# A change to a kernel

A Trainium2 kernel in raw Bass. Each change is traced through the code before it is run; then its result is given, and at the end why.

## The inputs

From the reference program:

~~~python
D_MODEL = 1024
BATCH = 1
SEQ = 2048
DEPTH = 1
F32 = jnp.float32
EPS = 1e-6
N_MEM = 256
D_MIX = D_MODEL
D_A = D_MIX // 4
D_B = D_MIX // 4
D_C = D_MIX // 4
D_D = D_MIX - D_A - D_B - D_C
HG_HEADS = 4
HG_DK = D_A // HG_HEADS
HG_DV = D_A // HG_HEADS
HG_CHUNK = 64
LRU_BLOCKS = 4
LRU_BW = D_B // LRU_BLOCKS
LRU_CONV = 4
LRU_C = 8.0
S5_GROUP = 16
S5_GROUPS = D_C // S5_GROUP
S5_STATE = 64
RW_HEADS = 4
RW_HD = D_D // RW_HEADS
RW_DECAY_LORA = 32
RW_A_LORA = 32
RW_G_LORA = 64
RW_LN_EPS = 64e-5
P_D = 3 * D_D + RW_DECAY_LORA + RW_A_LORA + RW_G_LORA
XA_HEADS = 4
XA_HD = D_MODEL // XA_HEADS
D_FF = 2816
FFN_CONV = 3
IN_SIZES = (D_A, D_A, D_A, D_A, D_B, D_B, D_C, P_D)
P_IN = sum(IN_SIZES)
IN_SPLITS = tuple(int(v) for v in np.cumsum(IN_SIZES)[:-1])
RW_SPLITS = tuple(int(v) for v in np.cumsum((D_D, D_D, D_D, RW_DECAY_LORA, RW_A_LORA, RW_G_LORA))[:-1])
kernel_name = 'hymba_style_hgrn2_rglru_s5_rwkv7_hybrid'
~~~

The reference program's inputs, by name, type and shape:

~~~text
x: float32 [1, 2048, 1024]
mem: float32 [1, 256, 1024]
lb_param: float32 [1, 256]
mix_norm: float32 [1, 1024]
w_in: float32 [1, 1024, 2688]
w_out: float32 [1, 1024, 1024]
hg_norm: float32 [1, 256]
lru_conv_w: float32 [1, 4, 256]
lru_conv_b: float32 [1, 256]
lru_wa: float32 [1, 4, 64, 64]
lru_ba: float32 [1, 4, 64]
lru_wx: float32 [1, 4, 64, 64]
lru_bx: float32 [1, 4, 64]
lru_lam: float32 [1, 4, 64]
lru_norm: float32 [1, 256]
s5_a_re: float32 [1, 16, 64]
s5_a_im: float32 [1, 16, 64]
s5_log_dt: float32 [1, 16]
s5_b_re: float32 [1, 16, 64, 16]
s5_b_im: float32 [1, 16, 64, 16]
s5_c_re: float32 [1, 16, 16, 64]
s5_c_im: float32 [1, 16, 16, 64]
s5_d: float32 [1, 256]
s5_w_glu: float32 [1, 256, 256]
s5_b_glu: float32 [1, 256]
s5_norm: float32 [1, 256]
rw_mu: float32 [1, 896]
rw_w0: float32 [1, 256]
rw_w_up: float32 [1, 32, 256]
rw_a0: float32 [1, 256]
rw_a_up: float32 [1, 32, 256]
rw_g_up: float32 [1, 64, 256]
rw_k_k: float32 [1, 256]
rw_k_a: float32 [1, 256]
rw_r_k: float32 [1, 4, 64]
rw_ln_g: float32 [1, 256]
rw_ln_b: float32 [1, 256]
xa_norm: float32 [1, 1024]
xa_mem_norm: float32 [1, 1024]
xa_wq: float32 [1, 1024, 1024]
xa_wkv: float32 [1, 1024, 2048]
xa_wo: float32 [1, 1024, 1024]
ffn_norm: float32 [1, 1024]
ffn_w_up: float32 [1, 1024, 5632]
ffn_conv_w: float32 [1, 3, 5632]
ffn_conv_b: float32 [1, 5632]
ffn_w_down: float32 [1, 2816, 1024]
final_norm: float32 [1024]
~~~

## The kernel

This version passes the check below. Parts that the changes do not touch are left out, as marked.

~~~python
from contextlib import ExitStack
import concourse.bass as bass
import numpy as np
from concourse import mybir
F32 = mybir.dt.float32
F32R = mybir.dt.float32r
I32 = mybir.dt.int32
ALU = mybir.AluOpType
ACT = mybir.ActivationFunctionType
AX_X = mybir.AxisListType.X
P = 128
SEQ, D_MODEL, N_MEM = 2048, 1024, 256
KT = D_MODEL // P
G2 = 2
TB = 512
NB = SEQ // TB
TC = 128
NCH = SEQ // TC
CB = TB // TC
# ... lines 20 to 22 left out
LRU_TAPS = 4
HD = 64
# ... lines 25 to 37 left out
    def __init__(self, sem, n=1, unit=1, seed=0):
        self.sem, self.n, self.unit, self.seed = sem, n, unit, seed
    def at(self, p, k=None, back=0):
        k = self.n if k is None else k + 1
        return self.sem, p * (self.n * self.unit) + ((self.seed - back) * self.n + k) * self.unit
# ... lines 43 to 45 left out
    def __init__(self, engine, sem, p=0, n=0):
        self.engine, self.sem, self.p, self.n, self.k = engine, sem, p, n, 0
    def done(self, instruction, signal=None, k=0):
# ... lines 49 to 57 left out
def load_constants(nc, ctx, mixers, D):
# ... lines 59 to 69 left out
    C = {"prm": prm, "ident": cst[:, 0:P], "headones": cst[:, P:2 * P], "ones": cst[:, 2 * P:3 * P], "reset": cst[:, 3 * P:],
# ... lines 71 to 96 left out
        own.done(act.activation(d[5], d[5], ACT.Exp, scale=-1.0))
        own.done(act.activation(d[5], d[5], ACT.Ln, bias=1.0))
# ... lines 99 to 117 left out
    I = {"space": ctx.enter_context(nc.sbuf_tensor("scan_in", [P, SCAN_IN], F32))}
    at = 0
# ... lines 120 to 133 left out
    at = bass.ds(n, 1)
# ... lines 135 to 138 left out
    at = bass.ds(n, 1)
    for name in ("va", "vd"):
        sp.dma_start(I[name, u], D[name][at].rearrange("a p b -> (a p) b")).then_inc(I["v_loaded", u].sem, 16)
def project_and_prepare(nc, ctx, D, C, I):
    with ExitStack() as mem:
# ... lines 144 to 147 left out
        def sig(name, n=1, unit=1, seed=0):
            return Signal(nc.alloc_semaphore(name), n, unit, seed)
# ... lines 150 to 161 left out
        T = {n: sb("t_" + n, [P, G2, TB]) for n in (
            "by", "f", "q", "ag", "e", "k", "csig", "a", "kk", "b", "kp", "dg", "bonus", "sq", "inv",
# ... lines 164 to 166 left out
        dz = T["inv"][:, 0]
# ... lines 168 to 187 left out
        tok_done, tok_out = sig("across_done", CB), sig("across_out", CB)
# ... lines 189 to 213 left out
        def _(sp):
# ... lines 215 to 258 left out
            def store_late(p, n):
                if n == 5:
                    sp.wait_ge(*tok_out.at(p))
# ... lines 262 to 276 left out
            def store_last(p):
# ... lines 278 to 296 left out
                sp.wait_ge(*tok_out.at(p))
# ... lines 298 to 348 left out
        def _(pe):
# ... lines 350 to 359 left out
            def run(p, has_next):
# ... lines 361 to 369 left out
                def small_products(n):
# ... lines 371 to 373 left out
                    if n in (6, 7):
                        t = n - 6
                        for part, rows in enumerate((slice(0, 32), slice(32, 64))):
                            for_act(2 * t + part, C["lora"][rows, 2 * part + t], z[rows, 0, 1:])
# ... lines 378 to 408 left out
                def proj_bank_free(n):
# ... lines 410 to 413 left out
                    elif p:
                        pe.wait_ge(*tok_out.at(p - 1))
# ... lines 416 to 456 left out
        def _(act):
# ... lines 458 to 462 left out
            def high_tokens(p):
                for k in range(KT):
# ... lines 465 to 467 left out
                    act.activation(hn[0][:, k], x_turned[:, k], ACT.Copy).then_inc(hn_high.sem, 1)
# ... lines 469 to 472 left out
            def high(p, n):
                act.wait_ge(*w_in[n % WR].at(p, n // WR))
                act.activation(w_high[:, n % WR], w_ring[:, n % WR], ACT.Copy).then_inc(w_high_ready.sem, 1)
# ... lines 476 to 479 left out
            def run(p, has_next):
# ... lines 481 to 494 left out
                def take(n, dst, func=ACT.Copy):
# ... lines 496 to 505 left out
                def root_b():
                    act.wait_ge(*vaux_out.at(p, 6))
                    own.done(act.activation(T["inv"][:, 0], T["inv"][:, 0], ACT.Sqrt), b_root)
# ... lines 509 to 528 left out
                for t in range(G2):
                    take_small(4 + t, T["dg"][:, t], ACT.Copy)
# ... lines 531 to 536 left out
                own.done(act.activation(T["inv"][:], T["inv"][:], ACT.Sqrt), ss_root)
# ... lines 538 to 551 left out
                own.done(act.activation(T["inv"][:], T["inv"][:], ACT.Exp, scale=-1.0))
# ... lines 553 to 556 left out
                for t in range(G2):
                    last = act.activation(T["inv"][:, t], T["inv"][:, t], ACT.Ln, bias=1.0, scale=C["lb"][:, t:t + 1])
                own.done(last, lb_log)
# ... lines 560 to 571 left out
                for t in range(G2):
                    last = act.activation(T["k"][:, t], T["k"][:, t], ACT.Copy, scale=C["one_minus_lb"][:, t:t + 1])
                own.done(last, k_ready)
# ... lines 575 to 580 left out
                for j in range(CB):
                    act.wait_ge(*tok_done.at(p, j))
                    own.done(act.activation(tok[:, j], tok_bank[j], ACT.Copy), tok_out, j)
# ... lines 584 to 597 left out
        def _(dve):
# ... lines 599 to 623 left out
            def run(p, has_next):
# ... lines 625 to 636 left out
                def convolve(t):
                    dve.wait_ge(*proj_out.at(p, 7 + t))
                    xc = T["xc"][:, t]
                    last = LRU_TAPS - 1
                    own.done(dve.tensor_scalar(xc, bx[:, t, last:last + TB], col(f"lru_conv_w{last}", t), col("lru_conv_b", t),
                                               ALU.mult, ALU.add))
                    for tap in range(last):
# ... lines 644 to 659 left out
                for t in range(G2):
                    dve.wait_ge(*vaux_done.at(p, 2 + t))
                    own.done(dve.tensor_scalar(T["inv"][:, t], aux_v[:], 1e-24, None, ALU.max), vaux_out, 2 + t)
                for t in range(G2):
                    k = z[:, 1 + t, 1:]
                    dve.wait_ge(*ss_root.at(p))
                    own.done(dve.reciprocal(T["inv"][:, t], T["inv"][:, t]))
                    own.done(dve.scalar_tensor_tensor(T["kk"][:, t], k, col("rw_k_k", t), T["inv"][:, t], ALU.mult, ALU.mult))
# ... lines 668 to 676 left out
                for t in range(G2):
                    dve.wait_ge(*proj_out.at(p, 11 + t))
                    own.done(dve.tensor_scalar(T["inv"][:, t], T["f"][:, t], -40.0, None, ALU.max),
# ... lines 680 to 689 left out
                for t in range(G2):
                    own.done(dve.tensor_tensor(T["e"][:, t], T["e"][:, t], T["inv"][:, t], ALU.add))
# ... lines 692 to 700 left out
                for t in range(G2):
                    dve.wait_ge(*th_ready.at(p, t))
                    own.done(dve.tensor_tensor(T["inv"][:, t], T["decay"][:, t], T["decay"][:, t], ALU.mult))
                    own.done(dve.scalar_tensor_tensor(T["gr"][:, t], T["inv"][:, t], 1.0, T["gr"][:, t], ALU.add, ALU.mult),
# ... lines 705 to 719 left out
                own.done(dve.tensor_scalar(T["inv"][:, 0], aux_v[:], 1.0 / (G2 * P), EPS, ALU.mult, ALU.add), vaux_out, 6)
                dve.wait_ge(*b_root.at(p))
                own.done(dve.reciprocal(T["inv"][:, 0], T["inv"][:, 0]))
                for t in range(G2):
                    own.done(dve.scalar_tensor_tensor(T["h"][:, t], T["h"][:, t], col("lru_norm", t), T["inv"][:, 0],
# ... lines 725 to 739 left out
    S = {n: sb("s5_" + n, shape) for n, shape in (
        ("raw", [P, 3, NG]), ("sign", [P, 2]), ("b_in", [P, 2, NG, GC]), ("c_in", [P, 2, NG, GC]), ("d_skip", [P, NG]),
        ("re", [P, L + 1, NG]), ("im", [P, L + 1, NG]), ("sre", [P, L + 1, NG]), ("sim", [P, L + 1, NG]), ("simb", [P, L + 1, NG]),
        ("b_bar", [P, 2, NG, GC]), ("b_pad", [P, NG, 3, GC]), ("c_pad", [P, NG, 2 * L, GC]), ("w_p", [P, NG, L, GC]),
        ("step_pow", [P, 2, 2, NG]), ("coef", [P, S5_STEPS, NG, 2]), ("corner", [P, P]), ("tmp", [P, NG, GC]), ("u_sub", [P, 2, L * NG * GC]), ("u_grouped", [P, 2, L * NG * GC]))}
# ... lines 745 to 767 left out
def s5_zeros(dve, me, S5):
    re, im = S5["re"], S5["im"]
    for x in (S5["b_pad"][:], S5["c_pad"][:, :, 0:S5_BLOCK - 1], re[:, 0], im[:, 0]):
        last = dve.memset(x, 0.0)
    me.done(last)
# ... lines 773 to 784 left out
def s5_step_power(dve, me, S5, n):
# ... lines 786 to 790 left out
    for half in range(2):
        r = slice(half * S5_STATE, (half + 1) * S5_STATE)
        dve.tensor_copy(c[r, :, half], parts[n][0][r])
        last = dve.tensor_scalar(c[r, :, 1 - half], parts[n][1][r], sign[r, 1:2], None, ALU.mult)
    me.done(last)
# ... lines 796 to 833 left out
def scan_chunks(nc, ctx, D, C, S5, I):
    with ExitStack() as mem:
# ... lines 836 to 839 left out
        def sig(name, n=1, unit=1, seed=0):
            return Signal(nc.alloc_semaphore(name), n, unit, seed)
        H = G2 * 2
        NL = len(LEVELS)
        NI = NL - 2
# ... lines 845 to 852 left out
        kc = [sb(f"kc{u}", [P, G2, TC]) for u in range(2)]
        small = [sb(f"small{u}", [P, 6, G2]) for u in range(2)]
        grow = sb("grow", [P, G2])
        scores_d = [sb(f"scores_d{u}", [P, 3, H, TC]) for u in range(2)]
        diag_a = sb("diag_a", [P, H, HD])
        scores_a = [sb(f"scores_a{u}", [P, H, TC]) for u in range(2)]
        low = sb("low", [P, H, HD])
        corner_d = [sb(f"corner_d{u}", [P, H, HD]) for u in range(2)]
        first = sb("first_off", [P, H, HD])
        off = sb("off", [P, NI, H, HD])
        invs = sb("invs", [P, 2, 2, G2, HD])
        w = sb("w", [P, 2, G2, HD])
        corner_y = sb("corner_y", [P, H, HD])
        inv = [sb(f"inv{u}", [P, H, TC]) for u in range(2)]
        bk_tok = [sb(f"bk_tok{u}", [P, 2, G2, TC]) for u in range(2)]
        kc_tok = [sb(f"kc_tok{u}", [P, G2, TC]) for u in range(2)]
        rhs = sb("rhs", [P, H, HD])
        sa = sb("sa", [P, H, HD])
        state_a = [sb(f"state_a{u}", [P, G2, HD]) for u in range(2)]
        state_d = [sb(f"state_d{u}", [P, G2, HD]) for u in range(2)]
        grown_a = sb("grown_a", [P, G2, HD])
        grown_d = sb("grown_d", [P, G2, HD])
        oy = [sb(f"oy{u}", [P, 2, G2, TC]) for u in range(2)]
        ps_t = bank("ps_t", [P, 2, TB])
        ps_k = bank("ps_k", [P, 2, TB])
        ps_g = bank("ps_g", [P, 2, TB])
        ps_q = bank("ps_q", [P, 2, TB])
        ident, level_mask, pair_mask = C["ident"], C["level_mask"], C["pair_mask"]
        eye = level_mask[:, NI + 1:NI + 2]
        Q, K, CUM, R, KP, KK, B = range(len(SCAN) - 1)
        BR, KPK, KPR = range(3)
        loaded, v_loaded = ([I[name, u] for u in range(2)] for name in ("loaded", "v_loaded"))
        mids, exp_d, kr_ready = (sig(n) for n in ("mids", "exp_d", "kr_ready"))
        exponents, exp_a, halves_ready = sig("exponents", 2), sig("exp_a", 2), sig("halves_ready")
        exp_qk, qk_ready = sig("exp_qk"), sig("qk_ready")
        t_done, low_out, corner_out = sig("t_done"), sig("low_out"), sig("corner_out")
        first_inv, off_ready = sig("first_inv"), sig("off_ready", NI)
# ... lines 890 to 896 stand in the diff
        diag_out = sig("diag_out", 1, 1, 1)
        rhs_done, rhs_ready, sa_done, sa_ready, ds_done = (sig(n) for n in (
            "rhs_done", "rhs_ready", "sa_done", "sa_ready", "ds_done"))
        states, out_done, oy_out = sig("states", 1, 1, 2), sig("out_done", 1, 1, 2), sig("oy_out", 1, 1, 2)
        stored = [sig(f"oy_stored{u}", 1, 16, 1) for u in range(2)]
        own = {n: sig("s2_own_" + n).sem for n in ("dve_a", "dve_b", "start", "s5", "s5_act")}
        s5_loaded, s5_tables, u_in = sig("s5_loaded", 2, 16), sig("s5_tables", 4, 16), sig("u_in", 1, 16)
        decay_arg, dt_done, angle, sines = sig("decay_arg"), sig("dt_done"), sig("angle"), sig("sines")
        block = mem.enter_context(nc.Block())
        LAST = NCH - 1
        def rows(q):
            return slice(q * HD, (q + 1) * HD)
        def slot(q, t):
            return q * G2 + t
        def head(q, t):
            return slice((t * 2 + q) * HD, (t * 2 + q + 1) * HD)
        def heads(mask, n):
            return mask.broadcast_to([P, H, n])
        def iterations(run):
            run(-1, -1, 1, 3, False)
            for i in range(NCH):
                run(i, i // 2, i % 2, min(3, LAST - i), True)
        @block.sync
        def _(sp):
            for s in stored:
                s.seed_by(sp)
            def run(i, k, u, steps, has_b):
                if steps > 0 and i > 0:
                    sp.wait_ge(*out_done.at(i + 1, back=2))
                    load_values(sp, D, I, i + 1, 1 - u)
                if steps > 2:
                    sp.wait_ge(*raw_used.at(i + 1))
                    load_chunk(sp, D, I, i + 3, 1 - u)
                if has_b:
                    sp.wait_ge(*oy_out.at(i))
                    sp.dma_start(D["oy"][bass.ds(i, 1)].rearrange("a p k t n -> (a p) k t n"), oy[u][:]).then_inc(stored[u].sem, 16)
            for name in ("raw", "sign"):
# ... lines 934 to 942 left out
        def _(pool):
# ... lines 944 to 947 left out
            def prepare(p, k, u):
                pool.wait_ge(*loaded[u].at(k))
                q, kk, cum = feats[u][:, Q], feats[u][:, K], feats[u][:, CUM]
                for part in PARTS:
                    for m in part:
# ... lines 953 to 956 left out
                        last = pool.tensor_tensor(x1, c1, middle, ALU.subtract)
                    last.then_inc(exponents.sem, 1)
                for n, part in enumerate(PARTS):
                    pool.wait_ge(*exp_a.at(p, n))
                    for m in part:
# ... lines 962 to 964 left out
                        last = pool.tensor_tensor(x1, x1, q1, ALU.mult)
                last.then_inc(halves_ready.sem, 1)
            def run(i, k, u, steps, has_b):
                if steps > 0:
                    n = i + 1
                    pool.wait_ge(*low_out.at(n))
                    pool.wait_ge(*inv_out.at(n - 1)) if has_b else None
                    for m in range(NI):
# ... lines 973 to 985 left out
        def _(act):
            act.wait_ge(C["prepared"], 1)
            for s in (cx_out, tok_out, oy_out, diag_out):
# ... lines 989 to 1007 left out
            def triangles_out(n, v):
                act.wait_ge(*t_done.at(n))
                act.activation(low[:].rearrange("p (q t) n -> p q (t n)", q=2), ps_t[:, :, 0:G2 * HD], ACT.Copy).then_inc(low_out.sem, 1)
                act.activation(corner_d[v][0:HD].rearrange("p (q t) n -> p q (t n)", q=2), ps_t[0:HD, :, G2 * HD:2 * G2 * HD],
                               ACT.Copy).then_inc(corner_out.sem, 1)
            def run(i, k, u, steps, has_b):
                n, v = i + 1, 1 - u
                has_a, has_prep = steps > 0, steps > 1
                if has_a:
                    for g in range(2):
                        act.wait_ge(*x0_done.at(n, g))
                        act.activation(invs[:, g, 0].rearrange("p t n -> p (t n)"), ps_g[:, g, P:2 * P], ACT.Copy).then_inc(x0_out.sem, 1)
                if has_b:
                    act.wait_ge(*rhs_done.at(i))
                    act.activation(rhs[:].rearrange("p (q t) n -> p q (t n)", q=2), ps_t[:, :, 2 * G2 * HD:3 * G2 * HD], ACT.Copy,
                                   scale=-1.0).then_inc(rhs_ready.sem, 1)
                if has_b:
                    act.wait_ge(*sa_done.at(i))
                    act.activation(sa[:].rearrange("p h n -> p (h n)"), ps_t[:, 1, 0:H * HD], ACT.Copy).then_inc(sa_ready.sem, 1)
                for level in range(NI - 1):
                    if has_a:
                        for g in range(2):
                            act.wait_ge(*x_done.at(n, 2 * level + g))
                            act.activation(invs[:, g].rearrange("p a t n -> p (a t n)"), ps_g[:, g, P:3 * P], ACT.Copy).then_inc(x_out.sem, 1)
                    if level == 0 and has_b:
                        act.wait_ge(*scored_a.at(i, 1))
                        for j in range(2):
                            last = act.activation(scores_a[u][rows(j), :, rows(j)], diag_a[rows(j)], ACT.Copy)
                        last.then_inc(diag_out.sem, 1)
                    if level == 0 and has_prep:
                        exp_halves(i + 2, u, 0)
                    if level == 1 and has_b:
                        act.wait_ge(*out_done.at(i))
                        act.wait_ge(*stored[u].at(k, back=1))
                        act.activation(oy[u][:].rearrange("p k t n -> p (k t n)"), ps_t[:, 0], ACT.Copy).then_inc(oy_out.sem, 1)
                    if level == 2 and has_prep:
                        act.wait_ge(*loaded[u].at(k + 1))
                        prepare_d(i + 2, u)
                        exp_halves(i + 2, u, 1)
# ... lines 1047 to 1064 stand in the diff
                if i < 0:
                    s5_sines()
            def s5_sines():
                act.wait_ge(*decay_arg.at(0))
                me.done(act.activation(s5_v[1][:], s5_v[1][:], ACT.Exp))
                act.wait_ge(*angle.at(0))
                me.done(act.activation(s5_v[3][:], s5_v[2][:], ACT.Sin))
                me.done(act.activation(s5_v[4][:], s5_v[2][:], ACT.Sin, scale=0.5), sines)
            me, s5_v = Own(act, own["s5_act"]), S5["v"]
            act.wait_ge(*loaded[0].at(0))
            prepare_d(0, 0)
            act.wait_ge(*s5_loaded.at(0, 1))
            me.done(act.activation(s5_v[0][:], S5["raw"][:, 2], ACT.Exp), dt_done)
            exp_halves(0, 0, 0)
            triangles_out(0, 0)
            exp_halves(0, 0, 1)
            prepare_a(0, 0)
            iterations(run)
        @block.vector
        def _(dve):
            start = Own(dve, own["start"])
            dve.wait_ge(C["prepared"], 1)
            for u in range(2):
                dve.wait_ge(*loaded[u].at(0))
                last = dve.memset(cs[u][:, :, 0:1], 0.0)
            start.done(last)
            dve.wait_ge(C["loaded"], C["loaded_n"])
            states.seed_by(dve)
            def hold(sem, value):
                dve.wait_ge(sem, value)
            def prepare_mid(p, k, u):
                dve.wait_ge(*loaded[u].at(k))
                mid, s = cs[u][:, :, 1 + MID], small[u]
                dve.tensor_scalar(s[:, 0], mid, -DECAY, None, ALU.mult)
                dve.tensor_scalar(s[:, 1], mid, DECAY, None, ALU.mult)
                dve.tensor_tensor(s[:, 2], cs[u][:, :, TC], mid, ALU.subtract).then_inc(mids.sem, 1)
            def prepare_kr(p, u):
                f = feats[u]
# ... lines 1103 to 1124 left out
            def kind(v, c, at):
                m = 0 if c == KPK else 1
                mask = pair_mask[:, m:m + 1].bitcast(I32).rearrange("p a (b n) -> p a b n", b=1).broadcast_to([P, 2, G2, TC])
                dve.copy_predicated(scores_d[v][:, c].rearrange("p (q t) n -> p q t n", q=2), mask,
                                    ps_k[:, :, at:at + G2 * TC].rearrange("p q (t n) -> p q t n", t=G2)).then_inc(kinds_out.sem, 1)
# ... lines 1130 to 1133 left out
            def wait_own(me, last):
                last.then_inc(me.sem, 1)
                me.k += 1
                hold(me.sem, me.p * me.n + me.k)
            def start_inverse(n):
                dve.wait_ge(*low_out.at(n))
                me.done(dve.tensor_tensor(first[:], low[:], heads(level_mask[:, 0:1], HD), ALU.mult))
                dve.tensor_tensor(invs[:, :, 1], eye.rearrange("p a (b n) -> p a b n", b=1).broadcast_to([P, 2, G2, HD]),
                                  first[:].rearrange("p (g t) n -> p g t n", g=2), ALU.subtract).then_inc(first_inv.sem, 1)
            me = Own(dve, own["dve_a"])
            def run(i, k, u, steps, has_b):
                n, v = i + 1, 1 - u
                has_a, has_prep = steps > 0, steps > 1
                def multiply(level):
                    for g in range(2):
                        dve.wait_ge(*y_done.at(n, 2 * level + g))
                        dve.tensor_tensor(w[:, g], eye.broadcast_to([P, G2, HD]), ps_g[:, g, 0:P].rearrange("p (t n) -> p t n", t=G2),
                                          ALU.subtract).then_inc(w_ready.sem, 1)
                if has_a:
# ... lines 1153 to 1163 left out
                    wait_own(me, pick(me, NI + 1, 0))
# ... lines 1165 to 1171 left out
                if has_prep:
# ... lines 1173 to 1194 left out
                if has_prep:
# ... lines 1196 to 1213 left out
                if has_a:
                    dve.wait_ge(*cy_done.at(n))
                    dve.tensor_copy(corner_y[HD:].rearrange("p (g t) n -> p g (t n)", g=2), ps_g[HD:, :, 0:P]).then_inc(cy_out.sem, 1)
                if has_prep:
# ... lines 1218 to 1228 left out
            for x in (scores_d, state_a, state_d, scores_a, inv):
                dve.memset(x[0][:], 0.0)
            prepare_kr(0, 0)
            for x in (state_a, state_d, scores_a, inv):
# ... lines 1233 to 1237 left out
        def _(pe):
            pe.wait_ge(C["loaded"], C["loaded_n"])
            out_done.seed_by(pe)
            def hold(at):
                pe.wait_ge(*at)
            def blocks():
                return ((j, rows(j)) for j in range(2))
            def triangles(n, v):
# ... lines 1246 to 1248 left out
                for t in range(G2):
                    for q, j in ((0, 0), (1, 1), (0, 1), (1, 0)):
                        pe.matmul(ps_t[rows(j), q, t * HD:(t + 1) * HD], bk[v][rows(q), 0, t, rows(j)], kr[v][rows(q), t, 0, rows(j)],
                                  start=True, stop=True)
                for t in range(G2):
                    for q in range(2):
                        mm = pe.matmul(ps_t[0:HD, q, (G2 + t) * HD:(G2 + t + 1) * HD], bk[v][rows(q), 0, t, 0:HD],
                                       kr[v][rows(q), t, 0, HD:], start=True, stop=True)
                mm.then_inc(t_done.sem, 1)
            def kind(v, c, at):
                for t in range(G2):
                    for q in range(2):
                        mm = pe.matmul(ps_k[:, q, at + t * TC:at + (t + 1) * TC], bk[v][rows(q), 0 if c == BR else 1, t],
                                       kr[v][rows(q), t, 0 if c == KPK else 1], start=True, stop=True)
                return mm
            def first_inverse(n):
                hold(first_inv.at(n))
                hold(cx_out.at(n, back=1))
                for g in range(2):
                    for t in range(G2):
                        for j, r in blocks():
                            mm = pe.matmul(ps_g[r, g, P + t * HD:P + (t + 1) * HD], invs[r, g, 1, t], ident[r, r], start=True, stop=True)
                    mm.then_inc(x0_done.sem, 1)
            def off_times(n, level):
                hold(off_ready.at(n, level))
                for g in range(2):
                    hold(x_out.at(n, 2 * (level - 1) + g) if level else x0_out.at(n, g))
                    for t in range(G2):
                        for j, r in blocks():
                            mm = pe.matmul(ps_g[r, g, t * HD:(t + 1) * HD], off[r, level, slot(g, t)], invs[r, g, 0, t], start=True, stop=True)
                    mm.then_inc(y_done.sem, 1)
            def new_inverse(n, level):
                for g in range(2):
                    hold(w_ready.at(n, 2 * level + g))
                    for t in range(G2):
                        for j, r in blocks():
                            pe.matmul(ps_g[r, g, P + t * HD:P + (t + 1) * HD], invs[r, g, 1, t], w[r, g, t], start=True, stop=True)
                        for j, r in blocks():
# ... lines 1287 to 1298 stand in the diff
                        mm = pe.matmul(ps_g[0:HD, g, P + t * HD:P + (t + 1) * HD], corner_y[HD:, slot(g, t)], inv[v][HD:, slot(g, t), HD:],
                                       start=True, stop=True)
                mm.then_inc(cx_done.sem, 1)
            def pairs(v, m, at):
                f, x = feats[v], halves[v]
                for t in range(G2):
                    if m == 0:
                        for q in range(2):
                            mm = pe.matmul(ps_q[0:HD, q, at * P + t * HD:at * P + (t + 1) * HD], x[rows(q), m, t, 0:HD], x[rows(q), m, t, HD:],
                                           start=True, stop=True)
                        continue
                    for q, j in ((0, 0), (1, 1), (0, 1), (1, 0)):
                        lhs, rhs_ = (f[rows(q), K, t], f[rows(q), Q, t]) if m is None else (x[rows(q), m, t],) * 2
                        mm = pe.matmul(ps_q[rows(j), q, at * P + t * HD:at * P + (t + 1) * HD], lhs[:, rows(j)], rhs_[:, rows(j)],
                                       start=True, stop=True)
                return mm
            def right_sides(i, k, u):
                hold(states.at(i, back=1))
                hold(v_loaded[u].at(k))
                hold(kinds_out.at(i))
                def to(q, t):
                    return ps_t[:, q, 2 * P + t * HD:2 * P + (t + 1) * HD]
                for t in range(G2):
                    for q in range(2):
                        pe.matmul(to(q, t), scores_d[u][:, KPK, slot(q, t)], vd[u][:, head(q, t)], start=t == 0, stop=False,
                                  skip_group_check=True)
                for t in range(G2):
                    for q in range(2):
                        mm = pe.matmul(to(q, t), kr[u][rows(q), t, 0], state_d[u][rows(q), t], start=False, stop=True, skip_group_check=True)
                mm.then_inc(rhs_done.sem, 1)
            def solved(i, u):
                hold(rhs_ready.at(i))
                hold(cx_out.at(i))
                for h in range(H):
                    mm = pe.matmul(ps_t[:, 1, h * HD:(h + 1) * HD], inv[u][:, h], rhs[:, h], start=True, stop=True)
                mm.then_inc(sa_done.sem, 1)
            def grown(i, u):
                hold(sa_ready.at(i))
                hold(tok_out.at(i))
                for t in range(G2):
                    for q in range(2):
                        pe.matmul(ps_t[rows(q), 1, 3 * P + t * HD:3 * P + (t + 1) * HD], kc_tok[u][:, t, rows(q)], va[u][:, head(q, t)],
                                  start=True, stop=True)
                for t in range(G2):
                    for q in range(2):
                        to = ps_t[rows(q), 1, 2 * P + t * HD:2 * P + (t + 1) * HD]
                        pe.matmul(to, bk_tok[u][:, 1, t, rows(q)], vd[u][:, head(q, t)], start=True, stop=False)
                        mm = pe.matmul(to, bk_tok[u][:, 0, t, rows(q)], sa[:, slot(q, t)], start=False, stop=True)
                mm.then_inc(ds_done.sem, 1)
            def outputs(i, u):
                hold(qk_ready.at(i))
                hold(diag_out.at(i))
                for part, state, x in ((0, state_a[u], qc[u]), (1, state_d[u], None)):
                    for t in range(G2):
                        for q in range(2):
                            pe.matmul(ps_t[rows(q), 0, (part * G2 + t) * TC:(part * G2 + t + 1) * TC], state[rows(q), t],
                                      kr[u][rows(q), t, 1] if part else x[rows(q), t], start=part == t == 0, stop=False, skip_group_check=True)
                for part, t, lhs, scores in [(part, t, lhs, scores) for t in range(G2)
                                             for part, lhs, scores in ((0, va, scores_a[u]), (1, sa, scores_d[u][:, BR]), (1, vd, scores_d[u][:, KPR]))]:
                    for q in range(2):
                        mm = pe.matmul(ps_t[rows(q), 0, (part * G2 + t) * TC:(part * G2 + t + 1) * TC],
# ... lines 1360 to 1368 stand in the diff
                has_a, has_prep = steps > 0, steps > 1
                if has_a:
                    hold(corner_out.at(n))
                    first_inverse(n)
                if has_b:
                    if not has_a:
                        hold(oy_out.at(i, back=1))
                    right_sides(i, k, u)
                if has_a:
                    off_times(n, 0)
                if has_b:
                    solved(i, u)
                if has_a:
                    new_inverse(n, 0)
                    hold(kinds_out.at(n, 1))
                    kind(v, KPR, 0).then_inc(kinds_done.sem, 1)
                    off_times(n, 1)
                    hold(halves_ready.at(n))
                    hold(scored_a.at(n - 1, 1)) if has_b else None
                    hold(qk_ready.at(n))
                    pairs(v, None, 0).then_inc(raw_used.sem, 1)
                    pairs(v, 6, 1)
                    new_inverse(n, 1)
                    pairs(v, 5, 2)
                    pairs(v, 4, 3).then_inc(pairs_a.sem, 1)
                if has_b:
                    grown(i, u)
                if has_a:
                    off_times(n, 2)
                if has_b:
                    outputs(i, u)
                if has_a:
                    new_inverse(n, 2)
                    hold(kinds_out.at(n, 2))
                    hold(qk_ready.at(n))
                    for m in range(2):
                        for t in range(G2):
                            pe.transpose(ps_k[:, 0, (2 * m + t) * TC:(2 * m + t + 1) * TC], bk[v][:, m, t], ident)
                    for t in range(G2):
                        mm = pe.transpose(ps_k[:, 1, t * TC:(t + 1) * TC], kc[v][:, t], ident)
                    mm.then_inc(turned_k.sem, 1)
# ... lines 1410 to 1429 stand in the diff
def memory_buffers(nc):
    top = nc.sbuf_top // 32 * 32 - MEM_KEPT
    M = {"base": top}
    for name, shape in (("mn", [P, KT, N_MEM]), ("ring", [P, KV_RING, D_MODEL]), ("kv", [P, 2 * KT, N_MEM])):
        M[name] = nc.alloc_sbuf_tensor_at("mem_" + name, shape, F32, offset=top)
        top += 4 * int(np.prod(shape[1:]))
    return M
def key_or_value(pe, M, n, out, loaded):
    pe.wait_ge(*loaded)
    for k in range(KT):
        mm = pe.matmul(out, M["ring"][:, n % KV_RING, k * P:(k + 1) * P], M["mn"][:, k], start=k == 0, stop=k == KT - 1)
    return mm
def state_space(nc, ctx, D, C, S5, M, I):
    with ExitStack() as mem:
        def sb(name, shape, dt=F32):
            return mem.enter_context(nc.sbuf_tensor(name, shape, dt))
        def sig(name, n=1, unit=1, seed=0):
            return Signal(nc.alloc_semaphore(name), n, unit, seed)
        NG, NP, GC, L = S5_GROUPS, S5_STATE, S5_WIDTH, S5_BLOCK
        NS = SEQ // L
        HALF = NS // 2
        PASSES5 = S5_STEPS + 1
        ON_ACT = 2
        NBANK = 8
        d_skip, b_pad, w_p, c_pad, u_sub = (S5[n] for n in ("d_skip", "b_pad", "w_p", "c_pad", "u_sub"))
        GATE, GLU = G2 * SEQ, G2 * G2 * P
        gate = I["space"][:, 0:GATE].rearrange("p (t n) -> p t n", t=G2)
        w_glu = I["space"][:, GATE:GATE + GLU].rearrange("p (k t n) -> p k t n", k=G2, t=G2)
        u_g = sb("u_g", [P, NG, NS])
        h = sb("s5_h", [P, NG, 2, 1 + HALF])
        flat = h[:].rearrange("p g a n -> p (g a n)")
        def h_even(g):
            return h[:, g, 0, 0:HALF]
        def h_odd_before(g):
            at = 2 * g * (1 + HALF) + HALF
            return flat[:, at:at + HALF]
        yt = sb("yt", [P, G2, SEQ])
        y_sub = u_sub[:].rearrange("p h (t c) -> p h t c", t=L)
        sq = u_g[:].rearrange("p g n -> p (g n)").rearrange("p (t n) -> p t n", t=G2)
        inv = sb("s5_inv", [P, SEQ])
# ... lines 1470 to 1473 left out
        for space, parts in ((gate[:].rearrange("p t n -> p (t n)"), 2), (yt[:].rearrange("p t n -> p (t n)"), 2), (inv[:], 1),
# ... lines 1475 to 1481 left out
        ps = mem.enter_context(nc.psum_tensor("s5_ps", [P, NBANK, TB], F32))
# ... lines 1483 to 1498 left out
        m_squared, m_ms, m_root, m_inv, m_scaled = (sig("s5_m_" + n) for n in ("squared", "ms", "root", "inv", "scaled"))
# ... lines 1500 to 1524 left out
        def _(act):
            for n in range(NBANK):
                act.wait_ge(*u_turned.at(0, n))
                act.activation(u_g[:, 2 * n:2 * n + 2].rearrange("p g n -> p (g n)"), ps[:, n], ACT.Copy).then_inc(u_out.sem, 1)
            for n in range(4):
                act.wait_ge(*wt_done.at(0, n))
                act.activation(w_in[:, 4 * n:4 * n + 4].rearrange("p g n -> p (g n)"), ps[:, 4 + n], ACT.Copy).then_inc(wt_out.sem, 1)
            for n in range(NBANK):
                act.wait_ge(*v_done.at(0, n))
                act.activation(h[:, 2 * n:2 * n + 2, :, 0:HALF].rearrange("p g a n -> p (g a) n"),
                               ps[:, n].rearrange("p (m n) -> p m n", m=4), ACT.Copy).then_inc(v_out.sem, 1)
            for n in range(S5_STEPS - ON_ACT, S5_STEPS):
                for g in range(NG):
                    for a in range(2):
                        at = slice(a * NP, (a + 1) * NP)
                        last = act.activation(step[n][:, g, at], S5["corner"][:, at], ACT.Copy, scale=S5["coef"][:, n, g, a:a + 1])
                last.then_inc(m_ready_act.sem, 1)
# ... lines 1542 to 1554 left out
            for j in range(MT):
                last = act.activation(m_t[:, j], m_t[:, j], ACT.Copy, scale=m_sq[:, j:j + 1])
            last.then_inc(m_scaled.sem, 1)
# ... lines 1558 to 1565 left out
            for b in range(NB):
                act.wait_ge(*n_out.at(0, b))
                act.activation(inv[:, b * TB:(b + 1) * TB], inv[:, b * TB:(b + 1) * TB], ACT.Sqrt).then_inc(n_root.sem, 1)
                if b < 2:
                    for k in range(4 * b, 4 * b + 4):
                        act.wait_ge(*m_turned.at(0, k // 2))
                        act.activation(M["mn"][:, k], ps[:, 4 + k // 2, k % 2 * N_MEM:(k % 2 + 1) * N_MEM], ACT.Copy,
                                       scale=col("xa_mem_norm", k)).then_inc(mn_ready.sem, 1)
            for n in range(KV_IN_S5):
                act.wait_ge(*kv_done.at(0, n))
                act.activation(M["kv"][:, n], ps[:, 4 + n % 4, 0:N_MEM], ACT.Copy).then_inc(kv_out.sem, 1)
        @block.vector
        def _(dve):
            me = Own(dve, own_v)
            tt, ts, stt = dve.tensor_tensor, dve.tensor_scalar, dve.scalar_tensor_tensor
            ADD, MUL = ALU.add, ALU.mult
# ... lines 1582 to 1588 left out
            for n in range(4):
                dve.wait_ge(*t_done.at(0, n))
                for g in range(4 * n, 4 * n + 4):
                    last = stt(taps[:, g], ident, d_skip[:, g:g + 1], ps[:, n, g % 4 * P:(g % 4 + 1) * P], MUL, ADD)
                last.then_inc(t_out.sem, 1)
# ... lines 1594 to 1617 left out
            for b in range(NB):
                at = slice(b * TB, (b + 1) * TB)
                dve.wait_ge(*n_done.at(0, b))
                ts(inv[:, at], ps[:, b], 1.0 / (G2 * P), EPS, MUL, ADD).then_inc(n_out.sem, 1)
            for b in range(NB):
                at = slice(b * TB, (b + 1) * TB)
                dve.wait_ge(*n_root.at(0, b))
                me.done(dve.reciprocal(inv[:, at], inv[:, at]))
                dve.wait_ge(*sq_ready.at(0, G2 * b + 1))
                for t in range(G2):
                    last = stt(yt[:, t, at], yt[:, t, at], col("s5_norm", t), inv[:, at], MUL, MUL)
                last.then_inc(yc_ready.sem, 1)
# ... lines 1630 to 1718 left out
def mix_out(nc, ctx, D, C, M):
    with ExitStack() as mem:
        def sb(name, shape, dt=F32):
            return mem.enter_context(nc.sbuf_tensor(name, shape, dt))
        def sig(name, n=1, unit=1, seed=0):
            return Signal(nc.alloc_semaphore(name), n, unit, seed)
# ... lines 1725 to 1748 left out
        S = {n: sig("m_" + n, 1, 1, seed) for n, seed in names.items()}
# ... lines 1750 to 1774 left out
            def hold(at):
                sp.wait_ge(*at)
                sp.sem_inc(sp_hold, 1)
# ... lines 1778 to 1863 left out
        def _(act):
# ... lines 1865 to 1873 left out
            def high(p, u):
# ... lines 1875 to 1877 left out
                act.activation(mix[u][0][:], whole[u][:], ACT.Copy).then_inc(S["mix_high"].sem, 1)
            def keep_kv(n):
                act.wait_ge(*kv_done.at(0, n))
                act.activation(M["kv"][:, KV0 + n], ps_kv[:, n % 2, 0], ACT.Copy).then_inc(kv_out.sem, 1)
            def first():
# ... lines 1883 to 1885 left out
                for j in range(PIECES):
                    at = slice(j * PK, (j + 1) * PK)
                    act.wait_ge(*w_in[j].at(0))
                    act.activation(w[0][:, at], w_raw[:, at], ACT.Copy).then_inc(w_high.sem, 1)
# ... lines 1890 to 1906 left out
        def _(dve):
# ... lines 1908 to 1914 left out
            def finish(p, u):
# ... lines 1916 to 1923 left out
                for t in range(G2):
                    last = dve.tensor_scalar(y[:, t], y[:, t], col("rw_ln_g", t), col("rw_ln_b", t), ALU.mult, ALU.add)
                me.done(last)
# ... lines 1927 to 1963 left out
def ffn_head(nc, D):
# ... lines 1965 to 1984 left out
    sem = nc.alloc_semaphore
# ... lines 1986 to 2002 left out
    def on_act(act):
        for what, side, name, to, sums in (("t", "t1", "p5", t5, t5_sum), ("w", "s1", "p5", w5, w5_sum), ("t", "t2", "p6", t6, t6_sum)):
            act.wait_ge(F[what + "_added"][side], 1)
            act.activation(to[:, 0], sums[:, 1], ACT.Copy).then_inc(F[what + "_high"][name], 1)
# ... lines 2007 to 2021 left out
def attend_memory(nc, ctx, D, C, M, F):
    with ExitStack() as mem:
        def sb(name, shape, dt=F32):
            return mem.enter_context(nc.sbuf_tensor(name, shape, dt))
        def sig(name, n=1, unit=1, seed=0):
            return Signal(nc.alloc_semaphore(name), n, unit, seed)
# ... lines 2028 to 2034 left out
        with ExitStack() as pre:
# ... lines 2036 to 2040 left out
            ps = pre.enter_context(nc.psum_tensor("m_ps", [P, 8, TB], F32))
# ... lines 2042 to 2057 left out
            with nc.Block() as block:
# ... lines 2059 to 2068 left out
                def _(act):
                    for n in range(KV0, KVT):
                        act.wait_ge(*kv_done.at(0, n - KV0))
                        act.activation(kv[:, n], ps[:, n % 4, 0:N_MEM], ACT.Copy).then_inc(kv_out.sem, 1)
                    for n in range(4 * XA_HEADS):
                        act.wait_ge(*vw_done.at(0, n))
                        h, j, half = n // 4, n // 2 % 2, n % 2
                        act.activation(val_w[0][:, h * MT + j, half * D_HALF:(half + 1) * D_HALF], ps[:, 4 + n % 4],
                                       ACT.Copy).then_inc(vw_high.sem, 1)
# ... lines 2078 to 2149 left out
        SCALE = XA_HD ** -0.5
# ... lines 2151 to 2154 left out
        S = {n: sig("s3_" + n) for n in names}
# ... lines 2156 to 2175 left out
            def hold(at):
                sp.wait_ge(*at)
                sp.sem_inc(own["sp_hold"], 1)
# ... lines 2179 to 2252 left out
        def _(act):
# ... lines 2254 to 2264 left out
            def parts(i, c, has_two_before, has_before, has_next, has_two_next):
# ... lines 2266 to 2269 left out
                for h in range(XA_HEADS):
                    s = ps_s[:, h // 2, h % 2 * N_MEM:(h % 2 + 1) * N_MEM]
                    last = act.activation(prob[:, h], s, ACT.Exp, bias=top[:, h:h + 1], scale=SCALE,
                                          accum_out=total[:, h:h + 1])
                last.then_inc(S["exp_done"].sem, 1)
# ... lines 2275 to 2277 left out
                for b in range(2):
                    act.wait_ge(*S[f"p_turned{b}"].at(p))
                    act.activation(prob_t[0][:, 4 * b:4 * b + 4].rearrange("p k n -> p (k n)"), ps_m[:, b], ACT.Copy)\
# ... lines 2281 to 2359 left out
def gated_mlp(nc, ctx, D, C, F):
    with ExitStack() as mem:
# ... lines 2362 to 2398 left out
        ps = mem.enter_context(nc.psum_tensor("ffn_ps", [P, NPS, TB], F32))
# ... lines 2400 to 2409 left out
        def rows(q, g):
            return raw[:, q, g * RAW_COLS:(g + 1) * RAW_COLS]
# ... lines 2412 to 2472 left out
        def _(sp):
# ... lines 2474 to 2497 left out
            def store_value(s):
# ... lines 2499 to 2502 left out
                sp.dma_start(D["values"][f, :, g * GT + first:(g + 1) * GT + 2], rows(s % 2, 1)[:, first:])\
# ... lines 2504 to 2599 left out
        def _(act):
            def w_round(name, s, src):
                act.activation(w_part(name, 0), src, ACT.Copy).then_inc(w_high[name], 1)
# ... lines 2603 to 2610 left out
            def t_raw_round(name, what, g):
# ... lines 2612 to 2614 left out
                act.activation(t_part(name, 0), tokens(what, g), ACT.Copy).then_inc(t_high[name], 1)
            def t_sum_round(name, side, g):
                act.wait_ge(t_added[side], g + 1)
                act.activation(t_part(name, 0), t_raw_sum(name), ACT.Copy).then_inc(t_high[name], 1)
            def t3_round(g):
# ... lines 2620 to 2622 left out
                act.activation(t_part("p7", 0), tokens("b12", g), ACT.Copy).then_inc(t_high["p7"], 1)
            def copy_p1(s):
# ... lines 2625 to 2627 left out
                act.activation(rows(s % 2, 0)[:, 2:2 + TB], bank("p1", s), ACT.Copy).then_inc(summed_up["p1"], 1)
            def tap_gate(s):
# ... lines 2630 to 2633 left out
                act.activation(gate[:, s % 2], rows(s % 2, 0)[:, 2:], ACT.Identity, bias=C["col"]("ffn_conv_b", s % FF_T),
# ... lines 2635 to 2647 left out
            def take_down(n):
# ... lines 2649 to 2656 left out
                act.activation(down_part(n, 0), slot(("down", n))[:, 0:VAL], ACT.Copy).then_inc(down_high, 1)
# ... lines 2658 to 2726 left out
        def _(dve):
# ... lines 2728 to 2778 left out
            def sum_u2(s):
                dve.wait_ge(summed_up["p1"], s + 1)
                dve.tensor_tensor(u2[:], bank("p6", s), rows(s % 2, 0)[:, 2:2 + TB], ALU.add).then_inc(summed_up["u2"], 1)
            def sum_u4(s):
                dve.wait_ge(summed_up["u2"], s + 1)
                dve.tensor_tensor(rows(s % 2, 0)[:, 2 + TB:], bank("p5", s), u2[:], ALU.add).then_inc(summed_up["u4"], 1)
            def sum_c12(s):
                dve.wait_ge(summed_up["u4"], s + 1)
                at = rows(s % 2, 0)[:, 2 + TB:]
# ... lines 2788 to 2791 left out
            def sum_c22(s):
# ... lines 2793 to 2795 left out
                dve.tensor_tensor(rows(s % 2, 1)[:, 2 + TB:], bank("p5", s), u3[:], ALU.add).then_inc(summed_up["c22"], 1)
            def sum_c21(s):
                dve.tensor_tensor(rows(s % 2, 1)[:, 2:2 + TB], bank("p4", s), u3[:], ALU.add).then_inc(summed_up["c21"], 1)
            def sum_c11(s):
                dve.wait_ge(multiplied["p2"], s + 1)
                at = rows(s % 2, 0)[:, 2:2 + TB]
# ... lines 2802 to 2805 left out
            def gate_tails(s):
                if s < FF_T:
                    dve.wait_ge(summed_up["c12"], s + 1)
                    dve.tensor_copy(tails[:, s], rows(s % 2, 0)[:, GT:]).then_inc(tail_done, 1)
                else:
                    dve.wait_ge(tail_done, s % FF_T + 1)
                    dve.tensor_copy(rows(s % 2, 0)[:, 0:2], tails[:, s % FF_T]).then_inc(tail_done, 1)
            def gate_tap_one(s):
# ... lines 2814 to 2817 left out
                dve.scalar_tensor_tensor(gate[:, s % 2], rows(s % 2, 0)[:, 1:1 + GT], C["col"]("ffn_conv_w1", s % FF_T),
                                         gate[:, s % 2], ALU.mult, ALU.add).then_inc(gate_one, 1)
            def gate_tap_two(s):
                dve.wait_ge(gate_one, s + 1)
                dve.scalar_tensor_tensor(gate[:, s % 2], rows(s % 2, 0)[:, 0:GT], C["col"]("ffn_conv_w0", s % FF_T),
# ... lines 2823 to 2972 left out
    at, n = {}, 0
    for name, a in parts.items():
        at[name] = n
        n += a.shape[1]
    return np.ascontiguousarray(np.concatenate(list(parts.values()), 1)), at
def constants():
# ... lines 2979 to 2983 left out
    pairs = np.concatenate([s < t, s <= t], 1)
    s, t = s % HD, t[:, :HD]
    levels = [(s // (2 * b) == t // (2 * b)) & (s % (2 * b) < b) & (t % (2 * b) >= b) for b in LEVELS[:0:-1]] + [s == t]
    return cst, np.concatenate([pairs, *levels], 1).astype(np.float32)
# ... lines 2988 to 3033 left out
def build(nc, D):
    with ExitStack() as ctx:
        with ExitStack() as mixers:
            C = load_constants(nc, ctx, mixers, D)
# ... lines 3038 to 3067 left out
~~~

## The check

Each version is built for the chip and then run in the instruction-level simulator with its race detector on. The run must end, and the outputs must be finite and agree with the reference within bounds. A version can fail by a data race, a semaphore race, a deadlock, NaN or inf, wrong values, a read of memory that it has not written, or a refusal by the build. The simulator fills memory that was never written with NaN and refuses most reads of bytes that still belong to an earlier tile. The race detector takes semaphore waits and drains, with what follows from them, as order. Queue order serves between TensorE's matmuls and transposes, except in the row-tile case below; on another engine it does not order a compute instruction's write after an earlier compute instruction's read, whatever the distance. It also counts as data races, when nothing orders them, two engines on one PSUM bank and 32-partition quadrant, reads included; two matmuls from different row tiles of one tiling mode into one bank and quadrant; and two Pool instructions in which different Q7 cores both read or both write the same 16 partitions, the cores being counted from each operand's start partition. A wait on an engine's compute instruction covers its earlier compute instructions. Most reads of SBUF or PSUM bytes last written under another tensor's name are refused, padding included.

## Change 1, to the kernel above

~~~diff
--- before.py
+++ after.py
@@ -890,7 +890,7 @@
         kinds_done, kinds_out = sig("kinds_done", 2), sig("kinds_out", 3)
         x0_done, x0_out = sig("x0_done", 2), sig("x0_out", 2)
         y_done, w_ready, x_done = sig("y_done", 2 * NI), sig("w_ready", 2 * NI), sig("x_done", 2 * NI)
-        x_out, inv_out = sig("x_out", 2 * (NI - 1)), sig("inv_out")
+        x_out, inv_first_out, inv_out = sig("x_out", 2 * (NI - 1)), sig("inv_first_out"), sig("inv_out")
         cy_done, cy_out, cx_done, cx_out = sig("cy_done"), sig("cy_out"), sig("cx_done"), sig("cx_out", 1, 1, 1)
         turned_k, tok_out = sig("turned_k"), sig("tok_out", 1, 1, 1)
         pairs_a, scored_a, raw_used = sig("pairs_a", 2), sig("scored_a", 2), sig("raw_used")
@@ -1047,18 +1047,18 @@
                     if level == 3 and has_prep:
                         prepare_a(i + 2, u)
                 if has_a:
+                    act.wait_ge(*turned_k.at(n))
+                    act.activation(bk_tok[v][:].rearrange("p a t n -> p (a t n)"), ps_k[:, 0], ACT.Copy)
+                    act.activation(kc_tok[v][:].rearrange("p t n -> p (t n)"), ps_k[:, 1, 0:G2 * TC], ACT.Copy).then_inc(tok_out.sem, 1)
                     for g in range(2):
                         act.wait_ge(*x_done.at(n, 2 * (NI - 1) + g))
                     act.activation(invs[0:HD, :, 0].rearrange("p g t n -> p g (t n)"), ps_g[0:HD, :, P:2 * P], ACT.Copy)
-                    for j in range(2):
-                        last = act.activation(inv[v][rows(j), :, rows(j)].rearrange("p (g t) n -> p g t n", g=2),
-                                              ps_g[rows(j), :, 2 * P:3 * P].rearrange("p g (t n) -> p g t n", t=G2), ACT.Copy)
-                    last.then_inc(inv_out.sem, 1)
+                    for j, done in ((1, inv_first_out), (0, inv_out)):
+                        act.activation(inv[v][rows(j), :, rows(j)].rearrange("p (g t) n -> p g t n", g=2),
+                                       ps_g[rows(j), :, 2 * P:3 * P].rearrange("p g (t n) -> p g t n", t=G2),
+                                       ACT.Copy).then_inc(done.sem, 1)
                     if has_prep:
                         triangles_out(n + 1, u)
-                    act.wait_ge(*turned_k.at(n))
-                    act.activation(bk_tok[v][:].rearrange("p a t n -> p (a t n)"), ps_k[:, 0], ACT.Copy)
-                    act.activation(kc_tok[v][:].rearrange("p t n -> p (t n)"), ps_k[:, 1, 0:G2 * TC], ACT.Copy).then_inc(tok_out.sem, 1)
                     act.wait_ge(*cx_done.at(n))
                     act.activation(inv[v][0:HD, :, HD:].rearrange("p (g t) n -> p g t n", g=2),
                                    ps_g[0:HD, :, P:2 * P].rearrange("p g (t n) -> p g t n", t=G2), ACT.Copy, scale=-1.0).then_inc(cx_out.sem, 1)
@@ -1287,12 +1287,13 @@
                             mm = pe.matmul(ps_g[r, g, 2 * P + t * HD:2 * P + (t + 1) * HD], w[r, g, t], invs[r, g, 1, t], start=True, stop=True)
                     mm.then_inc(x_done.sem, 1)
             def corner_times(n):
-                hold(inv_out.at(n))
+                hold(inv_first_out.at(n))
                 for g in range(2):
                     for t in range(G2):
                         mm = pe.matmul(ps_g[HD:, g, t * HD:(t + 1) * HD], corner_d[n % 2][0:HD, slot(g, t)], invs[0:HD, g, 0, t], start=True, stop=True)
                 mm.then_inc(cy_done.sem, 1)
             def corner_inverse(n, v):
+                hold(inv_out.at(n))
                 hold(cy_out.at(n))
                 for g in range(2):
                     for t in range(G2):
@@ -1360,9 +1361,10 @@
                                        sa[:, slot(q, t)] if lhs is sa else lhs[u][:, head(q, t)], scores[:, slot(q, t)],
                                        start=False, stop=True, skip_group_check=True)
                 mm.then_inc(out_done.sem, 1)
-            def first_kinds(n, v):
+            def first_kind(n, v):
                 hold(tok_out.at(n, back=1))
                 kind(v, KPK, 0)
+            def second_kind(n, v):
                 kind(v, BR, G2 * TC).then_inc(kinds_done.sem, 1)
             def run(i, k, u, steps, has_b):
                 n, v = i + 1, 1 - u
@@ -1410,20 +1412,23 @@
                     off_times(n, 3)
                     hold(scored_a.at(n, 0))
                     pairs(v, 3, 0)
+                    new_inverse(n, 3)
                     pairs(v, 2, 1)
-                    new_inverse(n, 3)
                     off_times(n, 4)
+                    pairs(v, 1, 2)
                     new_inverse(n, 4)
                     if has_prep:
                         triangles(n + 1, u)
-                    pairs(v, 1, 2)
                     pairs(v, 0, 3).then_inc(pairs_a.sem, 1)
                     corner_times(n)
+                    if has_prep:
+                        first_kind(n + 1, u)
                     corner_inverse(n, v)
                 if has_prep:
-                    first_kinds(n + 1, u)
+                    second_kind(n + 1, u)
             triangles(0, 0)
-            first_kinds(0, 0)
+            first_kind(0, 0)
+            second_kind(0, 0)
             iterations(run)
 MEM_KEPT = 3 * KT * N_MEM * 4 + 6 * D_MODEL * 4
 KV_IN_S5, KV_IN_MIX, KV_RING = 5, 6, 6
~~~

### Trace

1. The diff by hunk.
   - Signals: one new semaphore, `inv_first_out`, with n=1 and seed 0.
   - ACT tail of `run`: the `turned_k` wait and the `bk_tok`/`kc_tok` copies out of `ps_k` move ahead of the last `x_done` waits. The two `inv[v]` diagonal copies run j=1 first, and each increments its own semaphore.
   - PE `corner_times` holds `inv_first_out`; `corner_inverse` gains a hold on `inv_out`.
   - PE `first_kinds` splits into `first_kind` (KPK, with the `tok_out` hold) and `second_kind` (BR, with the `kinds_done` increment).
   - PE `run`: pairs 2 moves after `new_inverse(n, 3)`, and pairs 1 moves before `new_inverse(n, 4)`. `first_kind` goes between the corner products. The prologue calls both halves.

2. Counts of the new semaphore. ACT increments it once per `has_a` trip and PE waits once per `has_a` trip. For n=0, `at(0)` is 0·1+(0·1+1)=1; for n=7 it is 8; for the last n=15 it is 16. Trip i=15 has steps=0, so neither side runs. `inv_out` previously took one increment on the j=1 instruction and now takes one on the j=0 instruction, again last. Pool's `inv_out.at(n - 1)` therefore still means that all the copies are finished. Each semaphore has a single incrementing engine.

3. Could the moved ACT wait deadlock? Take n=7. ACT's level loop runs 0..NI-2. `off_times` goes up to 4, so NI=5 and the loop covers levels 0..3. At level 3 ACT waits on `x_done.at(n, 6)` and `(n, 7)`, which `new_inverse(n, 3)` signals. On PE the transposes ending in `mm.then_inc(turned_k.sem, 1)` precede `off_times(n, 3)`, hence precede `new_inverse(n, 3)`. By the time ACT reaches `turned_k.at(n)`, that PE point has already been passed. The same holds at n=0 and n=15. No cycle arises here.

4. Are the early writes of `bk_tok[v]` and `kc_tok[v]` safe against old readers? For n=7, v=1, the previous tenant is chunk 5, read by `grown(5, 1)` in PE trip i=5. `turned_k.at(7)` comes from PE trip i=6, and a wait on an engine's compute instruction covers its earlier compute instructions. `grown(6, 0)` in that trip reads the other buffer. The new reader, `grown(7, 1)`, holds `tok_out.at(7)`, value 9 with the seed, which arises from the `kc_tok` copy; the `bk_tok` copy is earlier on ACT and so covered.

5. Can `ps_k` be overwritten while ACT reads it? `first_kind(n + 1, u)` holds `tok_out.at(n + 1, back=1)`. For n=7 that value is 8+0+1=9, exactly the increment after the chunk 7 copies. Both banks are free of ACT then. DVE's reads of the KPR product in `ps_k` precede `kinds_out.at(n, 2)`, held before the transposes. The prologue value is 1, met by the seed. `second_kind` has no hold, but in every call it follows `first_kind` on PE, so the same wait covers it. In `run` it is reached only when steps>1, which implies `has_a`.

6. Are the operands of the earlier KPK product written? `kind(u, KPK, 0)` reads `bk[u]` and `kr[u]` slot 0 for chunk n+1. `triangles(n + 1, u)` reads `bk[u][..., 0, ...]` and `kr[u]` slot 0 earlier in the same PE trip, while KPK reads `bk` slot 1. The opening lines of `triangles` are left out, so the exact hold is unseen, but between `triangles` and the old place of the product the printed PE lines hold only `scored_a`-independent corner signals (`inv_out`, `cy_out`) and `tok_out`. In the prologue, `triangles(0, 0)` is followed directly by the old `first_kinds`, whose sole hold is a seeded value. So the hold inside `triangles` had to suffice for KPK already.

7. Does `corner_times` start too early? Its hold fires after ACT's j=1 copy, which reads `ps_g[64:128, :, 256:384]`. ACT's earlier copy to `invs[0:HD, :, 0]` is covered too, so the stationary/moving data from `invs` is ready. `corner_d` was held at the start of the trip through `corner_out.at(n)`. The outputs are `ps_g[HD:, g, 0:128]`: quadrants 2 and 3 of both banks.

   ACT may at that moment run the j=0 copy, reading `ps_g[0:64, :, 256:384]`: quadrants 0 and 1 of the same banks. The Trainium skill's page on PSUM states that a collision is per bank and 32-partition quadrant and that different quadrants of one bank may be accessed together. This is the closest access of the change, and the two sets are disjoint.

   DVE's following `tensor_copy` from `ps_g[HD:, :, 0:P]` also stays in quadrants 2 and 3, ordered by `cy_done`, so it does not meet the j=0 read either.

8. Row tiles around the corner products. `corner_times` contracts over partitions 0:64 and writes quadrants 2–3, where `new_inverse` with r=rows(1) wrote from row tile 64. ACT waited for both last `x_done` values before signalling, so those writes are complete. `corner_inverse` contracts over 64:128 and writes quadrants 0–1. Earlier row-0 writes there are complete by the same route, and ACT's j=0 read is closed by the new `hold(inv_out.at(n))`. It reads `inv[v][HD:, ..., HD:]`, written by j=1, and `corner_y`, held by `cy_out`. The inserted `kind` writes bank q of `ps_k` from row tile q, both halves agreeing, and does not touch `ps_g`.

9. Reordered pairs. All of pairs 3, 2, 1 and 0 follow `scored_a.at(n, 0)`, `halves_ready.at(n)` was held before the raw pairs, and the second `pairs_a` increment still follows pairs 0. Slots 0, 1, 2, 3 of `ps_q` keep their indices. Row tile q again writes bank q. No DVE read for this half can begin before the last one.

10. Later overwrites. `triangles_out(n + 1, u)` still follows the inverse copies and writes `low` and `corner_d[u]`; chunk n uses `corner_d[v]`. `low` for chunk n was consumed before the final `x_done`, through `off_ready` and `first_inv`. DVE's `start_inverse(n + 1)` rewrites only `invs[:, :, 1]`, last read by `new_inverse(n, 4)`, whereas `corner_times` reads slot 0. The next slot 0 write waits on `x0_done.at(n + 1)`, behind `corner_times` on PE. `first_inverse(n + 1)` still holds `cx_out` of n, whose ACT copy comes after every `ps_g` read by ACT.

11. Build side. No new tensor appears; the operands keep their shapes, partition starts and engines, as the split copies are the same instructions with increments. One semaphore is added; the whole kernel's total cannot be formed from the printed lines.

12. Weighing. The riskiest new access is the overlap of `corner_times` writing `ps_g[HD:]` with ACT's j=0 read of `ps_g[0:HD]`. It is closed by the copy order `((1, inv_first_out), (0, inv_out))` and by `hold(inv_out.at(n))` before quadrants 0–1 are written. The moved `ps_k` evacuation and early `first_kind` are closed by `tok_out`. What remains is the unseen opening of `triangles` and the semaphore total. The forecast is that the version passes.

Verdict before the run: it passes the check (chance of passing: 90 in 100).

### Result

The version passed the check. It also gave the right result on a Trainium2 chip.

## Why change 1 passed

A near version failed with a data race:

~~~text
PsumBankConflict: PSUM bank conflict (core 0): PE WRITE(ps_g) and the earlier Activation READ(ps_g) both use PSUM bank 4, partitions 64-95, and nothing orders them: the earlier instruction is Activation instruction #401 and engine PE is only synchronized with Activation instructions through #399.
Prior Instruction I-6028 : ACT Activation out=[dt.float32@inv0_set+32832:[[512, 64], [128, 4], [1, 64]]] in=[dt.float32@ps_g_set+65792:[[1024, 64], [512, 2], [1, 128]], 0, 1, 0] func=ActivationFunctionType.Copy  update:S[inv_out]++1
[cut]
~~~

From that version to this one:

~~~diff
--- before.py
+++ after.py
@@ -1053,10 +1053,9 @@
                     for g in range(2):
                         act.wait_ge(*x_done.at(n, 2 * (NI - 1) + g))
-                    act.activation(invs[0:HD, :, 0].rearrange("p g t n -> p g (t n)"), ps_g[0:HD, :, P:2 * P],
-                                   ACT.Copy).then_inc(inv_first_out.sem, 1)
-                    for j in range(2):
-                        last = act.activation(inv[v][rows(j), :, rows(j)].rearrange("p (g t) n -> p g t n", g=2),
-                                              ps_g[rows(j), :, 2 * P:3 * P].rearrange("p g (t n) -> p g t n", t=G2), ACT.Copy)
-                    last.then_inc(inv_out.sem, 1)
+                    act.activation(invs[0:HD, :, 0].rearrange("p g t n -> p g (t n)"), ps_g[0:HD, :, P:2 * P], ACT.Copy)
+                    for j, done in ((1, inv_first_out), (0, inv_out)):
+                        act.activation(inv[v][rows(j), :, rows(j)].rearrange("p (g t) n -> p g t n", g=2),
+                                       ps_g[rows(j), :, 2 * P:3 * P].rearrange("p g (t n) -> p g t n", t=G2),
+                                       ACT.Copy).then_inc(done.sem, 1)
                     if has_prep:
                         triangles_out(n + 1, u)
~~~

The easiest place to break is the early start of `corner_times`. It now holds only `inv_first_out` and writes `ps_g[HD:, g, t * HD:(t + 1) * HD]`, partitions 64-127 of both `ps_g` banks, while ACT may still be copying out of those banks.

What keeps it right is `for j, done in ((1, inv_first_out), (0, inv_out))`. The upper-half copy, which reads `ps_g[rows(j), :, 2 * P:3 * P]` with j=1, runs first and carries the increment. A wait on it covers the `invs[0:HD, :, 0]` copy before it. Only the j=0 read, partitions 0-63, can still run, and `hold(inv_out.at(n))` in `corner_inverse` orders it before the writes to `ps_g[0:HD, ...]`.

In the near version the increment sat on the `invs` copy and both diagonal copies followed, j=0 then j=1. The message fits: PE is synchronized through #399, and the unordered read is #401, on 64 partitions, updating `inv_out`, so it is the j=1 copy. The PE instruction is not named; `corner_times` is likely, as its writes cover partitions 64-95.

The deciding rule, one bank and one 32-partition quadrant, comes from the message and agrees with the Trainium skill's page on PSUM. Before the change, `hold(inv_out.at(n))` in `corner_times` covered both copies.

The trace in hindsight. The forecast was right. Step 7 decided it: j=0 reads partitions 0-63 while `corner_times` writes 64-127, with the j=1 copy already covered by the signal. Step 8 closed the other half with `hold(inv_out.at(n))`.

Step 6 rested on the left-out opening lines of `triangles`, though its argument from the prologue, where only a seeded hold lay between, is sound. Step 9's remark on the DVE reads of `ps_q` also rested on left-out lines. Step 11 left the semaphore total open. The pass settles these for the simulator and the build; the chip run separately gave the right result.

To carry over. When a semaphore wait is split so that TensorE starts earlier, list which ACT reads of the same PSUM banks are still unsignalled and check that none shares a 32-partition quadrant with the new early writes; the order of the copies before the signal decides it.
